# A change to a kernel

A Trainium2 kernel in raw Bass for eight cores. Each change is traced through the code before it is run; then its result is given, and at the end why.

## The inputs

From the reference program:

~~~python
D_MODEL = 1024
BATCH = 32
SEQ = 2048
DEPTH = 1
CHUNK = 64
LEFT_CHUNKS = 8
BAND = (LEFT_CHUNKS + 1) * CHUNK
MIX_W = D_MODEL
GROUP_W = MIX_W // 2
ATT_HEADS = 8
HEAD_DIM = GROUP_W // ATT_HEADS
CONV_GROUPS = 8
CONV_WIDTH = 3
MAX_REL = 128
IN_COLS = 8 * GROUP_W
LN_EPS = 1e-5
ALPHA = (2.0 * DEPTH) ** 0.25
BETA = (8.0 * DEPTH) ** -0.25
kernel_name = "hybrid_chunkattn_shortconv_deepnorm"
def setup_inputs(seed: int = 0) -> dict:
    key = jax.random.key(seed)
    ks = jax.random.split(key, 12)
    f32 = jnp.float32
    x = jax.random.normal(ks[0], (BATCH, SEQ, D_MODEL), f32)
    ln0_g = 1.0 + 0.01 * jax.random.normal(ks[1], (D_MODEL,), f32)
    ln0_b = 0.01 * jax.random.normal(ks[2], (D_MODEL,), f32)
    w_in = jax.random.normal(ks[3], (DEPTH, D_MODEL, IN_COLS), f32) * D_MODEL ** -0.5
    rel_bias = 0.1 * jax.random.normal(ks[4], (DEPTH, ATT_HEADS, 2 * MAX_REL + 1), f32)
    conv_w = jax.random.normal(ks[5], (DEPTH, CONV_WIDTH, GROUP_W), f32) * CONV_WIDTH ** -0.5
    conv_b = 0.01 * jax.random.normal(ks[6], (DEPTH, GROUP_W), f32)
    w_out = jax.random.normal(ks[7], (DEPTH, MIX_W, D_MODEL), f32) * (MIX_W ** -0.5) * BETA
    ln_g = 1.0 + 0.01 * jax.random.normal(ks[8], (DEPTH, D_MODEL), f32)
    ln_b = 0.01 * jax.random.normal(ks[9], (DEPTH, D_MODEL), f32)
    return {"x": x, "ln0_g": ln0_g, "ln0_b": ln0_b, "w_in": w_in, "rel_bias": rel_bias,
            "conv_w": conv_w, "conv_b": conv_b, "w_out": w_out, "ln_g": ln_g, "ln_b": ln_b}
~~~

## The kernel

This version passes the check below. Parts that the changes do not touch are left out, as marked.

~~~python
import numpy as np
import heapq
from contextlib import ExitStack
import concourse.bass as bass
import concourse.mybir as mybir
from concourse.bass_utils import run_bass_kernel_spmd
F32 = mybir.dt.float32
BF16 = mybir.dt.bfloat16
ALU = mybir.AluOpType
AF = mybir.ActivationFunctionType
N_CORES = 8
D = 1024
NCOLS = 4096
H = 8
DH = 64
NTB = 512
TPB = 4
LN_EPS = 1e-5
ALPHA = 2.0 ** 0.25
NSLOT = 10
ENGS = ("pe", "act", "dve", "pool", "sp")
LO = [max(0, 2 * j - 8) for j in range(8)]
HI = [min(7, 2 * j + 1) for j in range(8)]
NQ = [HI[j] - LO[j] + 1 for j in range(8)]
OFF = [64 * sum(NQ[:j]) for j in range(8)]
# ... lines 26 to 31 stand in the diff
    return 0.15 + n / 960.0 / rate
class Prog:
    def __init__(self):
        self.nodes = []
        self.res = {}
        self.keys = {}
    def _deps(self, reads, writes):
        deps = set()
        for r in reads:
            st = self.res.get(r)
            if st and st[0] is not None:
                deps.add(st[0])
        for w in writes:
            st = self.res.get(w)
            if st:
                if st[0] is not None:
                    deps.add(st[0])
                deps.update(st[1])
        return deps
    def _commit(self, n, reads, writes):
        for r in reads:
            self.res.setdefault(r, [None, set()])[1].add(n)
        for w in writes:
            self.res[w] = [n, set()]
    def _add(self, eng, fn, reads, writes, us, lat, key=None, mb=0.0):
        n = len(self.nodes)
        deps = self._deps(reads, writes)
        if key is not None:
            if key in self.keys:
                deps.add(self.keys[key])
            self.keys[key] = n
        self.nodes.append(dict(fn=fn, eng=eng, deps=sorted(deps), us=us, lat=lat, key=key, mb=mb, mark=False,
                               tag="%s<-%s" % (",".join(writes), ",".join(reads))))
# ... lines 65 to 88 stand in the diff
                gap = 0.0 if n["eng"] == "pe" and nd["eng"] == "pe" else nd["lat"] + LAT
                nd["alap"] = min(nd["alap"], n["alap"] - gap)
        left = [len(n["deps"]) for n in nodes]
        ready = [0.0] * len(nodes)
        free = {e: 0.0 for e in ENGS}
        avail = {e: [] for e in ENGS}
# ... lines 95 to 104 stand in the diff
            for e in ENGS:
                if e == "pe":
                    if pi < len(pe) and not left[pe[pi]]:
                        s = max(free[e], ready[pe[pi]])
                    else:
                        continue
                elif avail[e]:
                    s = max(free[e], min(ready[k] for k in avail[e]))
                else:
                    continue
                if best is None or s < best[0]:
                    best = (s, e)
            s, e = best
# ... lines 118 to 150 stand in the diff
            for k in self.order[e]:
                n = nodes[k]
                if e == "pool" and prev is not None:
                    n["deps"] = sorted(set(n["deps"]) | {prev})
                prev = k
                if n["key"] is not None:
                    cnt[n["key"]] = cnt.get(n["key"], 0) + 16
                    n["val"] = cnt[n["key"]]
                for d in n["deps"]:
                    if nodes[d]["key"] is None and not (e == "pe" and nodes[d]["eng"] == "pe"):
                        nodes[d]["mark"] = True
        for d in self.last[1]:
            if nodes[d]["key"] is None:
                nodes[d]["mark"] = True
        for e in ENGS:
            c = 0
            for k in self.order[e]:
                if nodes[k]["mark"]:
                    c += 1
                    nodes[k]["val"] = c
        esem = {e: es.enter_context(nc.semaphore("s_" + e)) for e in ENGS}
        dsem = {k: es.enter_context(nc.semaphore("d_" + k)) for k in cnt}
        stats = {e: [len(self.order[e]), 0] for e in ENGS}
        def wait(eng, e, deps, seen):
            need = {}
            for d in deps:
                n = nodes[d]
                if e == "pe" and n["eng"] == "pe":
                    continue
                k = ("d", n["key"]) if n["key"] is not None else ("e", n["eng"])
                need[k] = max(need.get(k, 0), n["val"])
            for k, v in need.items():
                if seen.get(k, 0) >= v:
                    continue
                seen[k] = v
                eng.wait_ge(esem[k[1]] if k[0] == "e" else dsem[k[1]], v)
                stats[e][1] += 1
        def run(e, eng):
            seen = {}
            for k in self.order[e]:
                n = nodes[k]
                wait(eng, e, n["deps"], seen)
                r = n["fn"](eng)
                if n["key"] is not None:
                    r.then_inc(dsem[n["key"]], 16)
                elif n["mark"]:
                    r.then_inc(esem[e], 1)
            if self.last[0] == e:
                wait(eng, e, self.last[1], seen)
        block = es.enter_context(nc.Block())
        @block.tensor
        def _(eng):
            run("pe", eng)
        @block.scalar
        def _(eng):
            run("act", eng)
        @block.vector
        def _(eng):
            run("dve", eng)
        @block.gpsimd
        def _(eng):
            run("pool", eng)
        @block.sync
        def _(eng):
            run("sp", eng)
        return stats
def build(nseq, seqlen):
    ntok = nseq * seqlen
    nbs = seqlen // NTB
    nblk = nseq * nbs
    nc = bass.Bass("TRN2", target_bir_lowering=False, dynamic_dma_scratch_size=512)
    es = ExitStack()
# ... lines 223 to 229 stand in the diff
    g1bc_d = din("g1bc", [128, D])
    b1bc_d = din("b1bc", [128, D])
    cst_d = din("cst", [128, 40])
    rtab_d = din("rtab", [128, 2048])
    out_d = nc.dram_tensor("out", [ntok, D], F32, kind="ExternalOutput").ap().rearrange(
        "(n p) d -> n p d", p=128)
    def sb(name, shape, dt):
        return es.enter_context(nc.sbuf_tensor(name, shape, dt))
    def ps(name, shape, dt):
        return es.enter_context(nc.psum_tensor(name, shape, dt))
    w_in_sb = sb("w_in_sb", [128, 8, NCOLS], BF16)
    w_out_sb = sb("w_out_sb", [128, 8, D], BF16)
    ag0 = sb("ag0", [128, D], F32)
    ab0 = sb("ab0", [128, D], F32)
    g1bc = sb("g1bc_sb", [128, D], F32)
    b1bc = sb("b1bc_sb", [128, D], F32)
    xs = sb("xs", [128, NSLOT, D], F32)
    xhb = sb("xhb", [128, 2, D], BF16)
    xnT = sb("xnT", [128, 2, 8, NTB], BF16)
    qT = sb("qT", [128, 4, NTB], BF16)
    kT = sb("kT", [128, 2, 4, NTB], BF16)
    vA_raw = sb("vA", [128, 2 * TPB * H * 65], BF16)
    vA = vA_raw[:, :].rearrange("p (s t h c) -> p s t h c", s=2, t=TPB, h=H)
    PT = sb("PT", [128, 2, PTW], BF16)
    etab = sb("etab", [128, H, 256], BF16)
    gate = sb("gate", [128, 2, TPB, 512], BF16)
    ytok = sb("ytok", [128, TPB, 512], BF16)
    pvs = sb("pvs", [128, 2, 2, 65], F32)
    yT = sb("yT", [128, 8, NTB], BF16)
    ubuf = sb("ubuf", [128, 2, NTB + 2], F32)
    acc = sb("acc", [128, NTB], F32)
    tz = sb("tz", [128, NTB], F32)
    tz2 = sb("tz2", [128, NTB], F32)
    halo = sb("halo", [128, 4, 2], F32)
    ident = sb("ident", [128, 128], BF16)
    cst = sb("cst_sb", [128, 40], F32)
    g0T = cst[:, 0:8]
    b0T = cst[:, 8:16]
    cwh = cst[:, 16:28]
    cbh = cst[:, 28:32]
    nrc = cst[:, 32:40]
    nhalf = sb("nhalf", [128, 1], F32)
    stats0 = sb("stats0", [128, 2 * TPB, 2, 6], F32)
# ... lines 273 to 280 stand in the diff
    ninv = sb("ninv", [128, 1], F32)
    NMM = 3
    mm = [ps("mm%d" % i, [128, 512], F32) for i in range(NMM)]
    mmb = [m[:, :].bitcast(BF16) for m in mm]
    sc = [ps("sc%d" % i, [128, 2, 512], F32) for i in range(2)]
    pv = ps("pv", [128, 2, 2, 65], F32)
    P = Prog()
    mmc = [0]
    def next_mm():
        i = mmc[0] % NMM
        mmc[0] += 1
        return i
    def slot_of(b, t):
        return (b * TPB + t) % NSLOT
    def load_tile(b, t):
# ... lines 296 to 304 stand in the diff
                                           channel_multiplier=1),
# ... lines 306 to 322 stand in the diff
                                              op0=ALU.mult), reads=["cst"], writes=["cw"])
    def scale_tab(v, nm):
# ... lines 325 to 361 stand in the diff
             writes=["v1_%d" % t for t in range(TPB)], us=0.25)
        if nblk > 2:
            for t in (0, 1):
                load_tile(2, t)
    def par(b, t):
        return (b % 2) * TPB + t
    def xh(b, t):
        if b == 0 and t >= 2:
            return ytok[:, 2 * (t - 2):2 * (t - 2) + 2, :].rearrange("p a c -> p (a c)"), "yh%d" % t
        return xhb[:, t % 2, :], "xhb%d" % (t % 2)
    def ln0_stats_k(b, t, k):
        s = slot_of(b, t)
        u = par(b, t)
        P.op("dve", lambda e: e.bn_stats(out=stats0[:, u, k, :], in_=xs[:, s, k * 512:(k + 1) * 512]),
             reads=["xs%d" % s], writes=["stats0_%d" % u], us=0.7)
    def ln0_aggr(b, t):
        u = par(b, t)
        P.op("dve", lambda e: e.bn_aggr(out=mv0[:, u, :], in_=stats0[:, u, :, :].rearrange("p a b -> p (a b)")),
             reads=["stats0_%d" % u], writes=["mv0_%d" % u], us=0.21)
        P.op("pool", lambda e: e.tensor_scalar(out=rstd0[:, u:u + 1], in0=mv0[:, u, 1:2], scalar1=LN_EPS,
                                               scalar2=None, op0=ALU.add),
             reads=["mv0_%d" % u], writes=["rstd0_%d" % u])
        P.op("pool", lambda e: e.tensor_tensor(out=rstd0[:, u:u + 1], in0=rstd0[:, u:u + 1],
                                               in1=nhalf[:, 0:1], op=ALU.pow),
             reads=["rstd0_%d" % u, "nhalf"], writes=["rstd0_%d" % u], us=0.57)
        if b <= 1:
            P.op("dve", lambda e: e.scalar_tensor_tensor(
                out=nmr0[:, t:t + 1], in0=mv0[:, u, 0:1], scalar=-1.0, in1=rstd0[:, u:u + 1],
                op0=ALU.mult, op1=ALU.mult),
                reads=["mv0_%d" % u, "rstd0_%d" % u], writes=["nmr0_%d" % t], us=0.17)
    def ln0_xhat(b, t):
        s = slot_of(b, t)
        u = par(b, t)
        v, vr = xh(b, t)
        P.op("act", lambda e: e.activation(out=v, in_=xs[:, s, :], func=AF.Identity,
                                           bias=nmr0[:, t:t + 1], scale=rstd0[:, u:u + 1]),
             reads=["xs%d" % s, "nmr0_%d" % t, "rstd0_%d" % u], writes=[vr], us=t_act(D, 2))
    def second_T(t):
        ln0_xhat(1, t)
        acts.add((1, t))
        v, vr = xh(1, t)
        P.dma("sp", lambda e: e.dma_start_transpose(out=xnT[:, 1, :, t * 128:(t + 1) * 128], in_=v),
              "tx%d" % t, reads=[vr], writes=["xnT1_%d" % t], mb=0.25, tr=True)
    def second_affine(kc):
        P.op("dve", lambda e: e.tensor_scalar(
# ... lines 407 to 412 stand in the diff
        v, vr = xh(b, t)
        acts.add((b, t))
        P.op("act", lambda e: e.activation(out=v, in_=xs[:, s, :], func=AF.Copy, scale=1.0 / ALPHA),
             reads=["xs%d" % s], writes=[vr], us=t_act(D))
        P.dma("sp", lambda e: e.dma_start_transpose(out=xnT[:, sl, :, t * 128:(t + 1) * 128], in_=v),
              "tx%d" % t, reads=[vr], writes=["xnT%d_%d" % (sl, t)], mb=0.25, tr=True)
    def affine(s, rs, tab, xres, rd):
        P.op("dve", lambda e: e.scalar_tensor_tensor(
            out=xs[:, s, :], in0=xs[:, s, :], scalar=rs, in1=tab[:], op0=ALU.mult, op1=ALU.add),
            reads=xres + rd, writes=xres, us=1.28)
    def ln0_res_a(b, t):
        s = slot_of(b, t)
        u = par(b, t)
        xr = ["xs%d" % s]
        P.op("dve", lambda e: e.scalar_tensor_tensor(
            out=xs[:, s, :], in0=xs[:, s, :], scalar=mv0[:, u, 0:1], in1=ag0[:],
            op0=ALU.subtract, op1=ALU.mult),
            reads=xr + ["mv0_%d" % u, "ag0"], writes=xr, us=1.28)
    def ln0_res_b(b, t):
        s = slot_of(b, t)
        u = par(b, t)
# ... lines 434 to 462 stand in the diff
        return (["xnT1k%d" % kc] if b == 1 else []) + ["xnT%d_%d" % (b % 2, tt) for tt in (range(TPB) if t is None else [t])]
    def wcol(c):
        if c < 8:
            return (c % 4) // 2 * 512 + c // 4 * 256 + c % 2 * 128
        return 2048 + c % 4 * 512 + {5: 0, 7: 128, 4: 256, 6: 384}[c // 4]
    def proj_fm(b, cc):
        sl = b % 2
        c0 = wcol(cc)
        i = next_mm()
        for kc in range(8):
# ... lines 473 to 479 stand in the diff
        sl = b % 2
        i = next_mm()
        for kc in range(8):
# ... lines 483 to 489 stand in the diff
        assert b == 0 or all((b, t) in acts for t in range(TPB))
        i = yield from proj_fm(b, p)
        P.op("act", lambda e, i=i: e.activation(out=qT[:, p, :], in_=mm[i][:, :], func=AF.Copy),
             reads=["mm%d" % i], writes=["qT%d" % p], us=t_act(512))
    def unit_k(b, p):
        i = yield from proj_fm(b, 4 + p)
        P.op("act", lambda e, i=i: e.activation(out=kT[:, b % 2, p, :], in_=mm[i][:, :], func=AF.Copy),
             reads=["mm%d" % i], writes=["kT%d_%d" % (b % 2, p)], us=t_act(512))
    def unit_v(b, t):
        sl = b % 2
        i = yield from proj_tm(b, t, 1024)
        P.op("act", lambda e, i=i: e.activation(
            out=vA[:, sl, t, :, 0:64], in_=mm[i][:, :].rearrange("p (h d) -> p h d", d=64),
            func=AF.Copy),
            reads=["mm%d" % i], writes=["v%d_%d" % (sl, t)], us=t_act(512))
    def unit_za(b, t):
        i = yield from proj_tm(b, t, 1536)
        P.op("act", lambda e, i=i: e.activation(out=tz[:], in_=mm[i][:, :], func=AF.Tanh, scale=0.5),
             reads=["mm%d" % i], writes=["tz"], us=t_act(512))
        P.op("dve", lambda e: e.scalar_tensor_tensor(
            out=gate[:, b % 2, t, :], in0=tz[:], scalar=1.0, in1=mm[i][:, :], op0=ALU.add, op1=ALU.mult),
            reads=["tz", "mm%d" % i], writes=["gate%d_%d" % (b % 2, t)], us=0.69)
    tzb = [(tz[:], ["tz"]), (tz2[:], ["tz2"])]
    yc_of = {}
    def unit_C(b, cc, first):
        i = yield from proj_fm(b, 20 + cc)
        P.op("act", lambda e, i=i: e.activation(out=ubuf[:, cc % 2, 2:NTB + 2], in_=mm[i][:, :], func=AF.Copy),
             reads=["mm%d" % i], writes=["u%d" % (cc % 2)], us=t_act(512))
# ... lines 518 to 542 left out
    def unit_h(b, cc, last=False):
        i = yield from proj_fm(b, 24 + cc)
        ur = "u%d" % (cc % 2)
        uhr = "uh%d" % (cc % 2)
        P.op("dve", lambda e, i=i: e.tensor_tensor(out=ubuf[:, cc % 2, 2:NTB + 2], in0=ubuf[:, cc % 2, 2:NTB + 2],
                                                   in1=mm[i][:, :], op=ALU.mult),
             reads=[ur, "mm%d" % i], writes=[ur], us=0.69)
        P.op("act", lambda e: e.activation(
            out=acc[:], in_=ubuf[:, cc % 2, 2:NTB + 2], func=AF.Identity, scale=cwh[:, 8 + cc:9 + cc],
            bias=cbh[:, cc:cc + 1]),
            reads=[ur, "cw"], writes=["acc"], us=t_act(512, 2))
        P.op("pool", lambda e: e.tensor_copy(out=halo[:, cc, :], in_=ubuf[:, cc % 2, NTB:NTB + 2]),
             reads=[ur], writes=["halo%d" % cc], us=0.3)
        def tap(k, off):
            P.op("dve", lambda e: e.scalar_tensor_tensor(
                out=acc[:], in0=ubuf[:, cc % 2, off:off + NTB], scalar=cwh[:, 4 * k + cc:4 * k + cc + 1], in1=acc[:],
                op0=ALU.mult, op1=ALU.add),
                reads=[ur, uhr, "cw", "acc"], writes=["acc"], us=0.75)
# ... lines 561 to 563 left out
            conv_fin(b, cc)
    def unit_O(b, t, hf):
        s = slot_of(b, t)
        xr_ = ["xs%d" % s]
        i = next_mm()
        for c in range(8):
            assert (yc_of[c - 4] if c >= 4 else yt_of[c // 2, t]) == b
            P.op("pe", lambda e, i=i, c=c: e.matmul(
                mm[i][:, :], lhsT=yT[:, c, t * 128:(t + 1) * 128],
                rhs=w_out_sb[:, c, hf * 512:(hf + 1) * 512], start=(c == 0), stop=(c == 7)),
# ... lines 574 to 595 stand in the diff
        n = b * TPB + t + NSLOT
        if n < ntok // 128:
            load_tile(n // TPB, n % TPB)
            ln0_tile(n // TPB, n % TPB)
            if n % TPB >= 2:
                ln0_act(n // TPB, n % TPB)
    def ln0_tile(b, t):
        ln0_stats_k(b, t, 0)
        ln0_stats_k(b, t, 1)
        ln0_aggr(b, t)
        ln0_res_a(b, t)
        ln0_res_b(b, t)
    def out_tile_a(b, t):
# ... lines 609 to 617 stand in the diff
        xr_ = ["xs%d" % s]
        affine(s, rstd1[:, t:t + 1], b1bc, xr_, ["rstd1_%d" % t, "b1bc"])
        P.dma("sp", lambda e: e.dma_start(out=out_d[n], in_=xs[:, s, :]), "st%d" % s, reads=xr_)
    ybuf = xnT[:, :, :, :].rearrange("p s k c -> p (s k c)").bitcast(F32).rearrange("p (t d) -> p t d", d=D)
    def unit_O_last(b, t, hf):
        s = slot_of(b, t)
        xr_ = ["xs%d" % s]
        i = next_mm()
        order = (4, 5, 6, 0, 1, 2, 3, 7)
        for n, c in enumerate(order):
            assert (yc_of[c - 4] if c >= 4 else yt_of[c // 2, t]) == b
            P.op("pe", lambda e, i=i, c=c, n=n: e.matmul(
                mm[i][:, :], lhsT=yT[:, c, t * 128:(t + 1) * 128],
                rhs=w_out_sb[:, c, hf * 512:(hf + 1) * 512], start=(n == 0), stop=(n == 7)),
                reads=["w_out%d" % c, ("yT%d_%d" % (c // 2, t)) if c < 4 else "yT%d" % c],
                writes=["mm%d" % i], us=0.2157)
            yield
        P.op("dve", lambda e, i=i: e.scalar_tensor_tensor(
            out=xs[:, s, hf * 512:(hf + 1) * 512], in0=xs[:, s, hf * 512:(hf + 1) * 512], scalar=1.0,
            in1=mm[i][:, :], op0=ALU.mult, op1=ALU.add, accum_out=sums[:, t, hf:hf + 1]),
            reads=xr_ + ["mm%d" % i], writes=xr_ + ["sum%d_%d" % (t, hf)], us=0.8)
        if hf == 1:
            ln1_last(b, t)
    def ln1_last(b, t):
        s = slot_of(b, t)
        n = b * TPB + t
        xr_ = ["xs%d" % s]
        yr = ["y%d" % t]
        P.op("dve", lambda e: e.scalar_tensor_tensor(
            out=sums[:, t, 2:3], in0=sums[:, t, 0:1], scalar=sums[:, t, 1:2], in1=ninv[:, 0:1],
            op0=ALU.add, op1=ALU.mult),
            reads=["sum%d_0" % t, "sum%d_1" % t, "ninv"], writes=["nm%d" % t], us=0.16)
        P.op("act", lambda e: e.activation(
            out=xhb[:, t % 2, :], in_=xs[:, s, :], func=AF.Square, bias=sums[:, t, 2:3], scale=1.0,
            accum_out=sums[:, t, 3:4]),
# ... lines 653 to 662 left out
        def second():
            P.op("dve", lambda e: e.scalar_tensor_tensor(
                out=xs[:, s, 0:512], in0=ybuf[:, t, 0:512], scalar=rstd1[:, t:t + 1], in1=b1bc[:, 0:512],
                op0=ALU.mult, op1=ALU.add),
                reads=yr + ["rstd1_%d" % t, "b1bc"], writes=["xa%d" % s], us=0.7)
            P.dma("sp", lambda e: e.dma_start(out=out_d[n][:, 0:512], in_=xs[:, s, 0:512]), "sta%d" % t,
                  reads=["xa%d" % s], mb=0.25)
        P.op("act", lambda e: e.activation(
            out=ybuf[:, t, 512:D], in_=ybuf[:, t, 512:D], func=AF.Copy, scale=rstd1[:, t:t + 1]),
            reads=yr + ["rstd1_%d" % t], writes=["yb%d" % t], us=t_act(512, 1))
        P.op("pool", lambda e: e.tensor_tensor(
            out=xs[:, s, 512:D], in0=ybuf[:, t, 512:D], in1=b1bc[:, 512:D], op=ALU.add),
            reads=["yb%d" % t, "b1bc"], writes=["xb%d" % s], us=1.3)
        P.dma("sp", lambda e: e.dma_start(out=out_d[n][:, 512:D], in_=xs[:, s, 512:D]), "stb%d" % t,
              reads=["xb%d" % s], mb=0.25)
        second()
    BATCH = [[(0, 1), (2,)], [(3,), (4,)], [(5,), (6, 7)]]
    def qk_batch(b, pair, nb, has_prev):
# ... lines 681 to 684 left out
        ends = []
        for x, grp in enumerate(BATCH[nb]):
            if not has_prev and grp[0] < 4:
                continue
            coff = 0
            for j in grp:
                n = NQ[j] * 64
                ks = sl if j >= 4 else 1 - sl
                kt = j % 4
                for hh in range(2):
                    P.op("pe", lambda e, x=x, n=n, coff=coff, ks=ks, kt=kt, hh=hh, j=j: e.matmul(
                        sc[x][:, hh, coff:coff + n],
# ... lines 697 to 703 stand in the diff
            j0 = grp[0]
            P.op("act", lambda e, x=x, j0=j0, w=w: e.activation(
                out=PT[:, :, OFF[j0]:OFF[j0] + w], in_=sc[x][:, :, 0:w], func=AF.Exp, scale=0.125),
                reads=["sc%d" % x], writes=["PT%d" % j for j in grp], us=t_act(2 * w))
            if 3 in grp or 1 in grp:
                c0 = OFF[0] + 64 if 1 in grp else OFF[2] + 5 * 64
                st = OFF[1] + 192 - c0 if 1 in grp else OFF[3] + 7 * 64 - c0
                P.op("pool", lambda e, c0=c0, st=st: e.memset(
                    PT[0:64, :, c0:c0 + 2 * st].rearrange("p h (a c) -> p h a c", c=st)[:, :, :, 0:64], 0.0),
                    writes=["PT%d" % j for j in ((0, 1) if 1 in grp else (2, 3))], us=0.3)
# ... lines 714 to 717 left out
    def near_bias(pair, j):
# ... lines 719 to 722 left out
        c0 = (q0 - 2 * j + 8) * 64
        P.op("dve", lambda e: e.tensor_tensor(
            out=PT[:, :, a0:a0 + n], in0=PT[:, :, a0:a0 + n],
            in1=etab[:, 2 * pair:2 * pair + 2, c0:c0 + n], op=ALU.mult),
            reads=["PT%d" % j, "etab"], writes=["PT%d" % j], us=t_dve(2 * n, 2.0))
    def pv_tile(b, pair, t, has_prev):
        sl = b % 2
        items = [j for j in range(t, t + 5) if has_prev or j >= 4]
        for hh in range(2):
            for idx, j in enumerate(items):
# ... lines 733 to 745 left out
    def pv_norm(b, pair, tp):
        g = pair // 2
        eng = "pool"
# ... lines 749 to 779 left out
    def at(pos, fn):
# ... lines 781 to 809 left out
    def block(b):
        has_prev = (b % nbs) != 0
        nxt = b + 1 if b + 1 < nblk else None
        first = not has_prev
        V = [unit_v(b, t) for t in range(TPB)]
        O = [unit_O(b - 1, t, hf) for t in range(TPB) for hf in range(2)] if b else []
# ... lines 816 to 823 left out
        if nxt is None:
            units = V + O + conv[0] + conv[1] + conv[2] + [unit_C(b, 3, first), unit_h(b, 3, True), unit_zc(b, 3), unit_B(b, 3, True)]
        elif b:
            units = V[0:2] + O[0:4] + V[2:4] + O[4:8]
        else:
            units = V
# ... lines 830 to 836 left out
        S = 8 * nu / 12.0 if nxt is not None else 8 * (nu - 3) / 12.35
# ... lines 838 to 878 left out
    for b in range(nblk):
        block(b)
    run_units([unit_O_last(nblk - 1, t, hf) for t in range(TPB) for hf in range(2)])
    drain()
    P.wait_all("sp", [n % s for s in range(NSLOT) for n in ("xs%d", "xa%d", "xb%d")])
# ... lines 884 to 886 left out
    stats["est"] = round(P.span, 1)
    es.close()
    return nc, stats
def _host_layout(ln0_g, ln0_b, w_in, rel_bias, conv_w, conv_b, w_out, ln_g, ln_b):
    f = np.float32
    kp = np.arange(128)[:, None, None]
    c = np.arange(4)[None, :, None]
    i = np.arange(64)[None, None, :]
    dist = (c - kp // 64) * 64 + i - (kp % 64)
    idx = np.clip(dist, -128, 128) + 128
    rb = np.asarray(rel_bias[0], f)
    rtab = np.ascontiguousarray(rb[:, idx].reshape(8, 128, 256).transpose(1, 0, 2)).reshape(128, 2048)
    rc = np.broadcast_to(rb[:, 256].reshape(1, 8), (128, 8))
    cw = np.asarray(conv_w[0], f).reshape(3, 4, 128).transpose(2, 0, 1).reshape(128, 12)
    cb = np.asarray(conv_b[0], f).reshape(4, 128).T
    cst = np.concatenate([np.asarray(ln0_g, f).reshape(8, 128).T, np.asarray(ln0_b, f).reshape(8, 128).T,
                          cw, cb, rc], axis=1)
    w = np.asarray(w_in[0], f)
    blk = lambda c: w[:, c * 128:(c + 1) * 128]
    order = [0, 1, 4, 5, 2, 3, 6, 7] + list(range(8, 16))
# ... lines 907 to 913 stand in the diff
        "w_out": np.ascontiguousarray(np.asarray(w_out[0], f)),
        "g0bc": bc(ln0_g), "b0bc": bc(ln0_b), "g1bc": bc(ln_g[0]), "b1bc": bc(ln_b[0]),
        "cst": np.ascontiguousarray(cst), "rtab": rtab,
    }
def kernel(x, ln0_g, ln0_b, w_in, rel_bias, conv_w, conv_b, w_out, ln_g, ln_b):
    x = np.asarray(x, np.float32)
    bsz, seqlen, d = x.shape
    nseq = bsz // N_CORES
    nc, _ = build(nseq, seqlen)
    shared = _host_layout(ln0_g, ln0_b, w_in, rel_bias, conv_w, conv_b, w_out, ln_g, ln_b)
    in_maps = []
    for c in range(N_CORES):
        m = dict(shared)
        m["x"] = np.ascontiguousarray(x[c * nseq:(c + 1) * nseq].reshape(nseq * seqlen, d))
        in_maps.append(m)
    res = run_bass_kernel_spmd(nc, in_maps, core_ids=list(range(N_CORES)))
    outs = [np.asarray(r["out"], np.float32).reshape(nseq, seqlen, d) for r in res.results]
    return np.concatenate(outs, axis=0)
~~~

## The check

Each version is built for the chip and then run in the instruction-level simulator with its race detector on. The run must end, and the outputs must be finite and agree with the reference within bounds. A version can fail by a data race, a semaphore race, a deadlock, NaN or inf, wrong values, a read of memory that it has not written, or a refusal by the build. The simulator fills memory that was never written with NaN and refuses most reads of bytes that still belong to an earlier tile.

## Change 1, to the kernel above

~~~diff
--- before.py
+++ after.py
@@ -26,6 +26,9 @@
 PTW = 64 * sum(NQ)
 LAT = 0.1
 DMA_MB = 0.3
+PASSES = 3
+EARLY = 10.0
+BACKLOG = 4.0
 def t_act(n, ptr=0):
     return 0.165 + 0.00083 * n + 0.115 * ptr
 def t_dve(n, rate=1.0):
@@ -65,24 +68,31 @@
         self._commit(n, reads, writes)
     def op(self, eng, fn, reads=(), writes=(), us=0.2):
         self._add(eng, fn, reads, writes, us, us + (0.17 if eng == "pe" else 0.0))
+    def any_op(self, choices, reads=(), writes=()):
+        us = max(c[1] for c in choices.values())
+        self._add(None, None, reads, writes, us, us)
+        self.nodes[-1]["choices"] = choices
     def dma(self, eng, fn, key, reads=(), writes=(), mb=0.5, tr=False):
         us = 1.15 if tr else 0.36
         self._add(eng, fn, reads, writes, us, 2.2 if tr else 1.7 + mb / DMA_MB, key, -mb if tr else mb)
     def wait_all(self, eng, names):
         self.last = (eng, sorted(self._deps((), names)))
-    def schedule(self, start):
+    def schedule(self, start, plan=None):
         nodes = self.nodes
         t = start
         for n in nodes:
-            n["alap"] = 1e9
             if n["eng"] == "pe":
                 n["alap"] = t
                 t += n["us"]
             else:
-                n["alap"] = t + 60.0
+                n["alap"] = 1e9
+            n["at"] = t
         succ = [[] for _ in nodes]
         for k in range(len(nodes) - 1, -1, -1):
             n = nodes[k]
+            if not succ[k]:
+                n["alap"] = min(n["alap"], n["at"] + 60.0)
+            n["alap"] -= n.get("early", 0.0)
             for d in n["deps"]:
                 succ[d].append(k)
                 nd = nodes[d]
@@ -95,10 +105,32 @@
         pe = [k for k, n in enumerate(nodes) if n["eng"] == "pe"]
         pi = 0
         order = {e: [] for e in ENGS}
+        took = [None] * len(nodes)
+        start_at = [0.0] * len(nodes)
         dmaq = 2.0
+        behind = 0.0
+        nxt = {e: 0 for e in ENGS}
+        def release(k):
+            n = nodes[k]
+            for e in (n["choices"] if n["eng"] is None else (n["eng"],)):
+                if e != "pe":
+                    avail[e].append(k)
+        def cost(k, e):
+            n = nodes[k]
+            return n["choices"][e][1] if n["eng"] is None else n["us"]
+        def urgent(e, s):
+            order_e, times = plan[0][e], plan[1]
+            while nxt[e] < len(order_e) and took[order_e[nxt[e]]] is not None:
+                nxt[e] += 1
+            out = []
+            for k in order_e[nxt[e]:nxt[e] + 16]:
+                if took[k] is None and not (not left[k] and ready[k] <= s + 1e-6):
+                    r = ready[k] if not left[k] else times[k] + max(0.0, plan[2] * 0.0)
+                    out.append((k, r))
+            return out
         for k, n in enumerate(nodes):
             if not left[k] and n["eng"] != "pe":
-                avail[n["eng"]].append(k)
+                release(k)
         done = 0
         while done < len(nodes):
             best = None
@@ -118,33 +150,67 @@
             if e == "pe":
                 k = pe[pi]
                 pi += 1
+                behind = s - nodes[k]["alap"]
             else:
-                k = min((k for k in avail[e] if ready[k] <= s + 1e-6), key=lambda k: (nodes[k]["alap"], k))
-                avail[e].remove(k)
+                cand = sorted((k for k in avail[e] if ready[k] <= s + 1e-6), key=lambda k: (nodes[k]["alap"], k))
+                if e == "sp" and dmaq - s > BACKLOG:
+                    cand = [k for k in cand if nodes[k]["mb"] < 0.0]
+                    if not cand:
+                        free[e] = min(s + 0.3, dmaq - BACKLOG)
+                        continue
+                k = cand[0]
+                if plan is not None and e != "sp":
+                    k = None
+                    ur = urgent(e, s)
+                    for c in cand:
+                        end = s + cost(c, e)
+                        if not any(r < end - 0.02 and nodes[u]["alap"] < nodes[c]["alap"]
+                                   and end > max(r, nodes[u]["alap"] + behind) + 0.05 for u, r in ur):
+                            k = c
+                            break
+                    if k is None:
+                        later = [r for u, r in ur if r > s + 1e-6]
+                        free[e] = min(later) if later else s + 0.05
+                        continue
+                for x in (nodes[k]["choices"] if nodes[k]["eng"] is None else (e,)):
+                    avail[x].remove(k)
             n = nodes[k]
-            free[e] = s + n["us"]
-            end = s + n["lat"]
+            took[k] = e
+            start_at[k] = s
+            us = cost(k, e)
+            free[e] = s + us
+            end = s + (us if n["eng"] is None else n["lat"])
             if n["mb"] > 0:
                 dmaq = max(dmaq, s + 0.9) + n["mb"] / DMA_MB
                 end = dmaq + 1.2
             elif n["mb"] < 0:
                 end = max(dmaq, s + 1.15) + 1.0
                 dmaq = max(dmaq, s + 0.15) - n["mb"] * 1.2 / DMA_MB
-            n["start"] = s
             n["end"] = end
             order[e].append(k)
             done += 1
             for m in succ[k]:
-                ne = nodes[m]["eng"]
-                ready[m] = max(ready[m], s if e == "pe" and ne == "pe" else end + LAT)
+                ready[m] = max(ready[m], s if e == "pe" and nodes[m]["eng"] == "pe" else end + LAT)
                 left[m] -= 1
-                if not left[m] and ne != "pe":
-                    avail[ne].append(m)
+                if not left[m] and nodes[m]["eng"] != "pe":
+                    release(m)
         self.order = order
+        self.took = took
         self.span = max(n["end"] for n in nodes)
+        return order, start_at, behind
     def emit(self, nc, es, start):
-        self.schedule(start)
         nodes = self.nodes
+        plan = self.schedule(start)
+        best = None
+        for _ in range(PASSES):
+            plan = self.schedule(start, plan)
+            if best is None or self.span < best[0]:
+                best = (self.span, self.order, self.took, plan[1])
+        self.span, self.order, took, self.start_at = best
+        for k, n in enumerate(nodes):
+            if n["eng"] is None:
+                n["eng"] = took[k]
+                n["fn"] = n["choices"][took[k]][0]
         cnt = {}
         for e in ENGS:
             prev = None
@@ -223,7 +289,7 @@
     def din(name, shape):
         return nc.dram_tensor(name, shape, F32, kind="ExternalInput").ap()
     x_d = din("x", [ntok, D]).rearrange("(n p) d -> n p d", p=128)
-    w_in_d = din("w_in", [8, 4, 128, 1024])
+    w_in_d = din("w_in", [32, 128, 1024])
     w_out_d = din("w_out", [D, D])
     g0bc_d = din("g0bc", [128, D])
     b0bc_d = din("b0bc", [128, D])
@@ -273,8 +339,6 @@
     mv0 = sb("mv0", [128, 2 * TPB, 2], F32)
     rstd0 = sb("rstd0", [128, 2 * TPB], F32)
     nmr0 = sb("nmr0", [128, TPB], F32)
-    stats1 = sb("stats1", [128, TPB, 2, 6], F32)
-    mv1 = sb("mv1", [128, TPB, 2], F32)
     rstd1 = sb("rstd1", [128, TPB], F32)
     rden = sb("rden", [128, 2, 2], F32)
     sums = sb("sums", [128, TPB, 4], F32)
@@ -296,9 +360,10 @@
         n = b * TPB + t
         s = slot_of(b, t)
         P.dma("sp", lambda e: e.dma_start(out=xs[:, s, :], in_=x_d[n]), "xl%d" % s, writes=["xs%d" % s])
-    for t in range(TPB):
+    load_tile(0, 0)
+    P.dma("sp", lambda e: e.dma_start(out=cst[:], in_=cst_d), "cst", writes=["cst"], mb=0.02)
+    for t in range(1, TPB):
         load_tile(0, t)
-    P.dma("sp", lambda e: e.dma_start(out=cst[:], in_=cst_d), "cst", writes=["cst"], mb=0.02)
     P.op("pool", lambda e: e.memset(ident[:], 0.0), writes=["ident"])
     P.op("pool", lambda e: e.affine_select(out=ident[:], in_=ident[:], pattern=[[-1, 128]],
                                            compare_op=ALU.not_equal, fill=1.0, base=0,
@@ -306,17 +371,21 @@
          reads=["ident"], writes=["ident"])
     P.op("pool", lambda e: e.memset(ninv[:], -1.0 / D), writes=["ninv"])
     P.op("pool", lambda e: e.memset(nhalf[:], -0.5), writes=["nhalf"])
-    vres = ["v%d_%d" % (s, t) for s in range(2) for t in range(TPB)]
-    P.op("dve", lambda e: e.memset(vA_raw[:], 2.0), writes=vres, us=3.5)
+    P.op("act", lambda e: e.activation(out=sums[:, 0, 0:1], in_=nhalf[:], func=AF.Exp),
+         reads=["nhalf"], writes=["sum0_0"], us=1.5)
+    P.op("pool", lambda e: e.memset(vA[:, 0, :, :, 64:65], 2.0),
+         writes=["v0_%d" % t for t in range(TPB)], us=0.25)
+    xn1 = ["xnT1_%d" % t for t in range(TPB)]
     def build_etab():
-        rtab_sb = xs[:, 6:8, :].rearrange("p a d -> p (a d)")
+        rtab_sb = xnT[:, 1, :, :].rearrange("p k c -> p (k c)").bitcast(F32)
+        P.dma("sp", lambda e: e.dma_start(out=rtab_sb, in_=rtab_d), "rtab", writes=xn1, mb=1.0)
         P.op("dve", lambda e: e.tensor_scalar(out=cst[:, 32:40], in0=cst[:, 32:40], scalar1=-1.0, scalar2=None,
                                               op0=ALU.mult), reads=["cst"], writes=["nrc"])
         for h in range(H):
             P.op("act", lambda e, h=h: e.activation(
                 out=etab[:, h, :], in_=rtab_sb[:, h * 256:(h + 1) * 256], func=AF.Exp,
                 bias=nrc[:, h:h + 1], scale=1.0),
-                reads=["xs6", "xs7", "nrc"], writes=["etab"], us=t_act(256, 1))
+                reads=xn1 + ["nrc"], writes=["etab"], us=t_act(256, 1))
         P.op("pool", lambda e: e.memset(etab[64:128, :, 0:64], 0.0), writes=["etab"], us=0.5)
     def scale_consts():
         P.op("dve", lambda e: e.tensor_scalar(out=cst[:, 16:32], in0=cst[:, 16:32], scalar1=0.5, scalar2=None,
@@ -325,37 +394,37 @@
         P.op("act", lambda e: e.activation(out=v[:], in_=v[:], func=AF.Copy, scale=ALPHA),
              reads=[nm], writes=[nm], us=t_act(D))
     vA1_f = vA_raw[:, TPB * H * 65:TPB * H * 65 + 2048].bitcast(F32)
-    early = [(xs[:, 4, :], ["xs4"]), (xs[:, 5, :], ["xs5"]), (xs[:, 8, :], ["xs8"]), (xs[:, 9, :], ["xs9"]),
-             (g1bc[:], ["g1bc"]), (b1bc[:], ["b1bc"]), (vA1_f, ["v1_%d" % t for t in range(TPB)])]
-    late_bufs = early[2:]
+    stage = [(xs[:, i, :], ["xs%d" % i]) for i in range(4, 10)] + [
+        (g1bc[:], ["g1bc"]), (b1bc[:], ["b1bc"]), (vA1_f, ["v1_%d" % t for t in range(TPB)])]
     nbuf = [0]
     def cast_w(bufs, src, dst, res):
         buf, br = bufs[nbuf[0] % len(bufs)]
         nbuf[0] += 1
         P.dma("sp", lambda e: e.dma_start(out=buf, in_=src), "ws_" + br[0], writes=br)
-        v = buf.rearrange("p (a c) -> p a c", c=512) if len(dst.shape) == 3 else buf
-        P.op("pool", lambda e: e.tensor_copy(out=dst, in_=v), reads=br, writes=[res], us=1.1)
+        v = buf.rearrange("p (a c) -> p a c", c=128) if len(dst.shape) == 3 else buf
+        P.any_op({"pool": (lambda e: e.tensor_copy(out=dst, in_=v), 1.25),
+                  "act": (lambda e: e.activation(out=dst, in_=v, func=AF.Copy), 1.05)}, reads=br, writes=[res])
     def load_tab(dst, src, res, scaled=False):
         P.dma("sp", lambda e: e.dma_start(out=dst[:], in_=src), "tab_" + res, writes=[res])
+        P.nodes[-1]["early"] = EARLY if scaled else 0.0
         if scaled:
             scale_tab(dst, res)
     def weight_stream():
-        for g in (0, 1, 3, 2, 4, 5, 6, 7):
-            for k in range(4):
-                cast_w(early if g in (0, 1, 3) else late_bufs, w_in_d[g, k],
-                       w_in_sb[:, 2 * k:2 * k + 2, g * 512:(g + 1) * 512], "w_in%d_%d" % (g, k))
-            if g == 1:
-                P.dma("sp", lambda e: e.dma_start(out=xs[:, 6:8, :].rearrange("p a d -> p (a d)"), in_=rtab_d),
-                      "rtab", writes=["xs6", "xs7"], mb=1.0)
-                build_etab()
-            if g == 3:
+        build_etab()
+        units = [0, 2, 1, 3, 4, 6, 5, 7] + list(range(12, 16)) + list(range(8, 12)) + list(range(16, 32))
+        bufs = stage
+        for n, u in enumerate(units):
+            if n == 20:
+                bufs = stage[4:]
+            if n == 24:
+                if nblk > 1:
+                    for t in range(TPB):
+                        load_tile(1, t)
                 load_tab(ag0, g0bc_d, "ag0", True)
                 load_tab(ab0, b0bc_d, "ab0", True)
-            if g in (4, 5) and nblk > 1:
-                for t in (0, 1):
-                    load_tile(1, 2 * (g - 4) + t)
+            cast_w(bufs, w_in_d[u], w_in_sb[:, :, u * 128:(u + 1) * 128], "w_in%d" % u)
         for kc in range(8):
-            cast_w(late_bufs, w_out_d[kc * 128:(kc + 1) * 128, :], w_out_sb[:, kc, :], "w_out%d" % kc)
+            cast_w(bufs, w_out_d[kc * 128:(kc + 1) * 128, :], w_out_sb[:, kc, :], "w_out%d" % kc)
         load_tab(g1bc, g1bc_d, "g1bc")
         load_tab(b1bc, b1bc_d, "b1bc")
         P.op("pool", lambda e: e.memset(vA[:, 1, :, :, 64:65], 2.0),
@@ -407,6 +476,7 @@
             out=xnT[:, 1, kc, :], in0=xnT[:, 1, kc, :], scalar1=g0T[:, kc:kc + 1], scalar2=b0T[:, kc:kc + 1],
             op0=ALU.mult, op1=ALU.add),
             reads=["cst"] + ["xnT1_%d" % t for t in range(TPB)], writes=["xnT1k%d" % kc], us=0.4)
+        P.nodes[-1]["early"] = 6.0 - 0.4 * kc
     def ln0_act(b, t):
         s = slot_of(b, t)
         sl = b % 2
@@ -434,29 +504,29 @@
         xr = ["xs%d" % s]
         affine(s, rstd0[:, u:u + 1], ab0, xr, ["rstd0_%d" % u, "ab0"])
     def first_T():
-        for kp in range(4):
-            i = next_mm()
-            for kk in range(2):
-                kc = 2 * kp + kk
-                for t in range(TPB):
-                    v, vr = xh(0, t)
-                    P.op("pe", lambda e, i=i, kc=kc, kk=kk, t=t, v=v: e.transpose(
-                        mmb[i][:, kk * 512 + t * 128: kk * 512 + (t + 1) * 128],
-                        v[:, kc * 128:(kc + 1) * 128], ident[:]),
-                        reads=[vr, "ident"], writes=["mm%d" % i], us=0.1)
-            for kk in range(2):
-                kc = 2 * kp + kk
-                src = mmb[i][:, kk * 512:(kk + 1) * 512]
-                if kp % 2 == 0:
-                    P.op("act", lambda e, src=src, kc=kc: e.activation(
-                        out=xnT[:, 0, kc, :], in_=src, func=AF.Identity,
-                        bias=b0T[:, kc:kc + 1], scale=g0T[:, kc:kc + 1]),
-                        reads=["mm%d" % i, "cst"], writes=["xnTk%d" % kc], us=0.65)
-                else:
-                    P.op("dve", lambda e, src=src, kc=kc: e.tensor_scalar(
-                        out=xnT[:, 0, kc, :], in0=src, scalar1=g0T[:, kc:kc + 1], scalar2=b0T[:, kc:kc + 1],
-                        op0=ALU.mult, op1=ALU.add),
-                        reads=["mm%d" % i, "cst"], writes=["xnTk%d" % kc], us=0.65)
+        bank = [sc[kp // 2][:, kp % 2, :].bitcast(BF16) for kp in range(4)]
+        def warm(n):
+            for _ in range(n):
+                P.op("pe", lambda e: e.matmul(pv[:, :, :, :].rearrange("p a b c -> p (a b c)")[:, 0:128],
+                                              lhsT=ident[:], rhs=ident[:], start=True, stop=True),
+                     reads=["ident"], writes=["pv"], us=0.11)
+        for t in range(TPB):
+            v, vr = xh(0, t)
+            for kc in range(8):
+                P.op("pe", lambda e, kc=kc, t=t, v=v: e.transpose(
+                    bank[kc // 2][:, kc % 2 * 512 + t * 128: kc % 2 * 512 + (t + 1) * 128],
+                    v[:, kc * 128:(kc + 1) * 128], ident[:]),
+                    reads=[vr, "ident"], writes=["tb%d" % (kc // 2)], us=0.1)
+            warm({1: 12, 2: 8}.get(t, 0))
+        for kc in range(8):
+            src = bank[kc // 2][:, kc % 2 * 512:kc % 2 * 512 + 512]
+            P.any_op({"act": (lambda e, src=src, kc=kc: e.activation(
+                          out=xnT[:, 0, kc, :], in_=src, func=AF.Identity,
+                          bias=b0T[:, kc:kc + 1], scale=g0T[:, kc:kc + 1]), 0.77),
+                      "dve": (lambda e, src=src, kc=kc: e.tensor_scalar(
+                          out=xnT[:, 0, kc, :], in0=src, scalar1=g0T[:, kc:kc + 1], scalar2=b0T[:, kc:kc + 1],
+                          op0=ALU.mult, op1=ALU.add), 0.54)},
+                     reads=["tb%d" % (kc // 2), "cst", "sc%d" % (kc // 4)], writes=["xnTk%d" % kc])
     def xr(b, kc, t=None):
         if b == 0:
             return ["xnTk%d" % kc]
@@ -473,7 +543,7 @@
             P.op("pe", lambda e, i=i, kc=kc: e.matmul(
                 mm[i][:, :], lhsT=w_in_sb[:, kc, c0:c0 + 128], rhs=xnT[:, sl, kc, :],
                 start=(kc == 0), stop=(kc == 7)),
-                reads=["w_in%d_%d" % (c0 // 512, kc // 2)] + xr(b, kc), writes=["mm%d" % i], us=0.2157)
+                reads=["w_in%d" % (c0 // 128)] + xr(b, kc), writes=["mm%d" % i], us=0.2157)
             yield
         return i
     def proj_tm(b, t, c0):
@@ -483,7 +553,7 @@
             P.op("pe", lambda e, i=i, kc=kc, t=t, c0=c0: e.matmul(
                 mm[i][:, :], lhsT=xnT[:, sl, kc, t * 128:(t + 1) * 128], rhs=w_in_sb[:, kc, c0:c0 + 512],
                 start=(kc == 0), stop=(kc == 7)),
-                reads=["w_in%d_%d" % (c0 // 512, kc // 2)] + xr(b, kc, t), writes=["mm%d" % i], us=0.2157)
+                reads=["w_in%d" % (c0 // 128 + k) for k in range(4)] + xr(b, kc, t), writes=["mm%d" % i], us=0.2157)
             yield
         return i
     def unit_q(b, p):
@@ -574,22 +644,29 @@
                 reads=["w_out%d" % c, ("yT%d_%d" % (c // 2, t)) if c < 4 else "yT%d" % c],
                 writes=["mm%d" % i], us=0.2157)
             yield
-        P.op("dve", lambda e, i=i: e.tensor_tensor(
-            out=xs[:, s, hf * 512:(hf + 1) * 512], in0=xs[:, s, hf * 512:(hf + 1) * 512],
-            in1=mm[i][:, :], op=ALU.add),
-            reads=xr_ + ["mm%d" % i], writes=xr_, us=0.69)
-        P.op("dve", lambda e: e.bn_stats(out=stats1[:, t, hf, :], in_=xs[:, s, hf * 512:(hf + 1) * 512]),
-             reads=xr_, writes=["stats1_%d" % t], us=0.7)
+        P.op("dve", lambda e, i=i: e.scalar_tensor_tensor(
+            out=xs[:, s, hf * 512:(hf + 1) * 512], in0=xs[:, s, hf * 512:(hf + 1) * 512], scalar=1.0,
+            in1=mm[i][:, :], op0=ALU.mult, op1=ALU.add, accum_out=sums[:, t, hf:hf + 1]),
+            reads=xr_ + ["mm%d" % i], writes=xr_ + ["sum%d_%d" % (t, hf)], us=0.77)
         if hf == 1:
-            P.op("dve", lambda e: e.bn_aggr(out=mv1[:, t, :], in_=stats1[:, t, :, :].rearrange("p a b -> p (a b)")),
-                 reads=["stats1_%d" % t], writes=["mv1_%d" % t], us=0.21)
-            P.op("pool", lambda e: e.tensor_scalar(out=rstd1[:, t:t + 1], in0=mv1[:, t, 1:2], scalar1=LN_EPS,
-                                                   scalar2=None, op0=ALU.add),
-                 reads=["mv1_%d" % t], writes=["rstd1_%d" % t])
-            P.op("pool", lambda e: e.tensor_tensor(out=rstd1[:, t:t + 1], in0=rstd1[:, t:t + 1],
-                                                   in1=nhalf[:, 0:1], op=ALU.pow),
-                 reads=["rstd1_%d" % t, "nhalf"], writes=["rstd1_%d" % t], us=0.57)
+            ln1_stats(t, s)
             out_tile(b, t)
+    def ln1_stats(t, s):
+        xr_ = ["xs%d" % s]
+        P.op("dve", lambda e: e.scalar_tensor_tensor(
+            out=sums[:, t, 2:3], in0=sums[:, t, 0:1], scalar=sums[:, t, 1:2], in1=ninv[:, 0:1],
+            op0=ALU.add, op1=ALU.mult),
+            reads=["sum%d_0" % t, "sum%d_1" % t, "ninv"], writes=["nm%d" % t], us=0.2)
+        P.op("act", lambda e: e.activation(
+            out=xhb[:, t % 2, :], in_=xs[:, s, :], func=AF.Square, bias=sums[:, t, 2:3], scale=1.0,
+            accum_out=sums[:, t, 3:4]),
+            reads=xr_ + ["nm%d" % t], writes=["xhb%d" % (t % 2), "ssq%d" % t], us=1.35)
+        P.op("pool", lambda e: e.tensor_scalar(
+            out=rstd1[:, t:t + 1], in0=sums[:, t, 3:4], scalar1=1.0 / D, scalar2=LN_EPS, op0=ALU.mult, op1=ALU.add),
+            reads=["ssq%d" % t], writes=["rstd1_%d" % t])
+        P.op("pool", lambda e: e.tensor_tensor(out=rstd1[:, t:t + 1], in0=rstd1[:, t:t + 1],
+                                               in1=nhalf[:, 0:1], op=ALU.pow),
+             reads=["rstd1_%d" % t, "nhalf"], writes=["rstd1_%d" % t], us=0.57)
     def out_tile(b, t):
         out_tile_a(b, t)
         out_tile_b(b, t)
@@ -609,9 +686,9 @@
         s = slot_of(b, t)
         xr_ = ["xs%d" % s]
         P.op("dve", lambda e: e.scalar_tensor_tensor(
-            out=xs[:, s, :], in0=xs[:, s, :], scalar=mv1[:, t, 0:1], in1=g1bc[:],
-            op0=ALU.subtract, op1=ALU.mult),
-            reads=xr_ + ["mv1_%d" % t, "g1bc"], writes=xr_, us=1.28)
+            out=xs[:, s, :], in0=xs[:, s, :], scalar=sums[:, t, 2:3], in1=g1bc[:],
+            op0=ALU.add, op1=ALU.mult),
+            reads=xr_ + ["nm%d" % t, "g1bc"], writes=xr_, us=1.28)
     def out_tile_b(b, t):
         s = slot_of(b, t)
         n = b * TPB + t
@@ -697,7 +774,7 @@
                         lhsT=kT[64 * hh:64 * hh + 64, ks, pair, kt * 128:(kt + 1) * 128],
                         rhs=qT[64 * hh:64 * hh + 64, pair, LO[j] * 64:(HI[j] + 1) * 64], start=True, stop=True),
                         reads=["kT%d_%d" % (ks, pair), "qT%d" % pair], writes=["sc%d" % x],
-                        us=n / 2400.0 + 0.002 if hh else (0.194 if coff == 0 else 0.004))
+                        us=n / 2400.0 + 0.002 if hh else (0.194 if not ends and coff == 0 else 0.004))
                 coff += n
             ends.append((x, grp, coff))
         for x, grp, w in ends:
@@ -907,7 +984,7 @@
     for cc in range(4):
         order += [20 + cc, 28 + cc, 16 + cc, 24 + cc]
     wp = np.concatenate([blk(c) for c in order], axis=1)
-    wp = wp.reshape(4, 2, 128, 8, 512).transpose(3, 0, 2, 1, 4).reshape(8, 4, 128, 1024)
+    wp = wp.reshape(8, 128, 32, 128).transpose(2, 1, 0, 3).reshape(32, 128, 1024)
     bc = lambda v: np.ascontiguousarray(np.broadcast_to(np.asarray(v, f).reshape(1, D), (128, D)))
     return {
         "w_in": np.ascontiguousarray(wp),
~~~

### Trace

1. The hunks in order.
- Constants `PASSES`, `EARLY`, `BACKLOG`: scheduling only.
- `any_op`: a node whose engine is chosen in `schedule`.
- `schedule`/`emit`: new priorities, `urgent`, four passes, engine fixed from `took`.
- `w_in_d` becomes [32,128,1024]; `stats1` and `mv1` removed.
- `cst` load moved earlier; whole-`vA_raw` memset replaced by a column-64 memset of slot 0; a dummy Exp into `sums[:,0,0:1]`.
- `rtab` staged in `xnT[:,1]`; `stage` list, `cast_w` on pool or act, new `weight_stream`.
- `early` on `second_affine`.
- `first_T`: transposes into the four banks of `sc[0]`, `sc[1]` under names `tb0..tb3`; warm matmuls into `pv`; evacuation by act or dve.
- Projection reads renamed `w_in%d`.
- `unit_O`, `ln1_stats`, `out_tile_a`: LN1 from `sums`, with `xhb` as scratch.
- One `us` estimate; host layout of `wp`.

2. Scheduler. Can it stall for ever? On sp, `free[e] = min(s + 0.3, dmaq - BACKLOG)` exceeds s because the branch needs `dmaq - s > BACKLOG`. Elsewhere a candidate is refused only if some r < end - 0.02, and the fallback `s + 0.05` advances time. A stale plan time r ≤ s refuses c only for an untaken u with smaller alap. A dependency always has alap no larger than its consumer's, so the untaken node of least alap is never refused. `best` takes `order` and `took` from one pass, and `n["eng"]` is set before the marks are computed, so waits use the chosen engine.

3. Weight layout. `wp.reshape(8,128,32,128).transpose(2,1,0,3)` gives unit u = [p, kc, c] = wp[kc*128+p, u*128+c]. The destination `w_in_sb[:, :, u*128:(u+1)*128]` is [128,8,128], and the source view `c=128` is [128,8,128]. `units` holds 0..7, 12..15, 8..11, 16..31: all 32. `proj_tm` with c0=1024 reads `w_in8..11`, with 1536 `w_in12..15`. Every name has a writer.

4. Staging. For n=0..19 the nine buffers rotate, xs4..xs9 last used at n=18 (xs4), 19 (xs5), 11..14 (xs6..xs9). From n=20 `stage[4:]` is xs8, xs9, g1bc, b1bc, vA1_f. `load_tile(1,t)` at n=24 writes slots 4..7, and its write of `xs4..xs7` depends on the cast readers. `load_tile(2,0..1)` into slots 8, 9 and `load_tab(g1bc)` are traced after the last cast, under the same names. The act copy fp32 to bf16 from SBUF to SBUF is legal.

5. `vA`. Slot 0 column 64 is set by the new memset and slot 1 column 64 after staging under `v1_*`. `unit_v` writes columns 0:64, so all 65 columns have a writer. The PV lines are left out.

6. `rtab` in `xnT[:,1]`: 8×512 bf16 = 8192 bytes = 2048 fp32, matching `rtab_d`. The DMA writes `xnT1_0..3`, the eight Exp read those names, and `second_T` writes `xnT1_t`, so it waits for the Exp readers. This requires `weight_stream()` to be traced before `second_T`; the call sites are left out.

7. LN1. `sums[:,t,2]` = (s0+s1)·(−1/D) = −mean. Square with that bias accumulates Σ(x−mean)², and rstd = (ssq/D+eps)^−0.5. `out_tile_a` forms (x−mean)·g1, and `affine` applies rstd and b1. The rewrite of `xs` waits for the Square, a reader of `xs%d`. The scratch write takes the name `xhb%d`, which orders it against the transposing DMA that reads `vr`. The dummy Exp writes `sum0_0`, the name `unit_O` later writes. All closed by name.

8. `first_T`, producer side. `sc[i]` is [128,2,512] fp32, two banks, so `bank[kp]` is one bank of 1024 bf16. With t as the outer loop, the last writer of `tb0` is t=3, kc=1; of `tb3`, t=3, kc=7. The evacuation of kc reads `tb(kc//2)`, so it starts after the final write to its own bank, while PE is still writing other banks. The later QK matmuls write `sc%d` and wait for readers of `"sc%d" % (kc // 4)`: kc 0..3 → sc0, kc 4..7 → sc1, which matches `kp // 2`. The warm matmuls write 128 of 260 columns of `pv` under `pv`, in another bank.

9. `first_T`, consumer side. kc=0 reads `bank[0][:, 0:512]` and kc=1 reads `bank[0][:, 512:1024]`: the same 2 KiB bank, all 128 partitions. The removed code chose the engine by `kp % 2`, so both halves of a bank went to one engine. Now each kc is a separate `any_op` over act and dve. Does anything order kc=0 against kc=1? Both only read `tb0`, `cst`, `sc0`, and they write `xnTk0` and `xnTk1`. `_deps` links a read only to the last writer, so no edge joins two readers.

10. Which engines are picked? kc=0 and kc=1 share the same dependencies and so the same `ready`. `release` puts both in `avail["act"]` and `avail["dve"]`. In the engine loop act comes first and wins the tie; its candidates sort by alap, and `xnTk0` is needed first by the projection, so act takes kc=0 for 0.77 µs. Dve, if free at the same s, takes kc=1. Then dve is free at +0.54 and takes kc=2, and act at +0.77 takes kc=3, while kc=2 runs until +1.08: bank 1 is split as well. Competing casts on act could shift this, but these eight nodes feed the first matmul and carry low alap. All four pairs staying on one engine would need dve or act to be busy throughout.

11. Could other waits order a split pair? Act waits on `s_pe` and `d_cst`, dve the same. No printed dependency makes dve wait on an `s_act` value at or past kc=0 before kc=1, directly or through another engine. The Trainium skill, "PSUM — Partial Sum Buffer", states that ScalarE and VectorE touching one bank and quadrant at once collide, read against read included and at disjoint columns too, and that readers get wrong data. The split pair is such a conflict.

12. Build. SBUF shrinks by `stats1` and `mv1`. PSUM stays 3+4+1 = 8 banks. The `accum_out` forms are those of `unit_O_last` and `ln1_last`, with one PSUM input on dve. Semaphore keys grow by about two `ws_` names.

13. Weighing. Layout, staging, `rtab` and LN1 close by name and arithmetic. The open fault is the pair of unordered reads of one `sc` bank by act and dve in `first_T`, met in the first block before any projection. It depends on the engine assignment, which step 10 makes very likely to split a pair. The remaining doubt is whether the detector reports read against read. The forecast is a PSUM bank conflict.

Verdict before the run: it fails with a data race (chance of passing: 27 in 100).

### Result

The version failed with a data race.

~~~text
PsumBankConflict: PSUM bank conflict (core 0): DVE READ(sc0) and the earlier Activation READ(sc0) both use PSUM bank 3, partitions 0-31, and nothing orders them: the earlier instruction is Activation instruction #7 and engine DVE is only synchronized with Activation instructions through #6.
Prior Instruction I-9738 : ACT Activation out=[dt.bfloat16@xnT_set:[[8192, 128], [1, 512]]] in=[dt.bfloat16@sc0_set:[[2048, 128], [1, 512]], dt.float32@cst_sb_set+8:[[40, 128], [1, 1]], dt.float32@cst_sb_set:[[40, 128], [1, 1]], 0] func=ActivationFunctionType.Identity  update:S[s_act]++1
Current Instruction I-12258 : DVE TensorScalarPtr out=[dt.bfloat16@xnT_set+512:[[8192, 128], [1, 512]]] in=[dt.bfloat16@sc0_set+512:[[2048, 128], [1, 512]], dt.float32@cst_sb_set+1:[[40, 128], [1, 1]], dt.float32@cst_sb_set+9:[[40, 128], [1, 1]]] op0=AluOpType.mult reverse0=False op1=AluOpType.add reverse1=False apply_transpose=False is_tensor_scalar_addr=False is_scalar_tensor_tensor=False is_tensor_tensor_scan=False negate_second_output=False  update:S[s_dve]++1
~~~

## Trying a fix

Steps 9 to 11 found this. Activation #7 reads `sc0_set` from 0 (kc=0), DVE from +512 (kc=1), both in bank 3; DVE is synchronized only through #6. A repair must order each pair. Writing `tb%d` too adds that edge and keeps the engine choice.

~~~diff
--- before.py
+++ after.py
@@ -527,5 +527,6 @@
                           out=xnT[:, 0, kc, :], in0=src, scalar1=g0T[:, kc:kc + 1], scalar2=b0T[:, kc:kc + 1],
                           op0=ALU.mult, op1=ALU.add), 0.54)},
-                     reads=["tb%d" % (kc // 2), "cst", "sc%d" % (kc // 4)], writes=["xnTk%d" % kc])
+                     reads=["tb%d" % (kc // 2), "cst", "sc%d" % (kc // 4)],
+                     writes=["xnTk%d" % kc, "tb%d" % (kc // 2)])
     def xr(b, kc, t=None):
         if b == 0:
~~~

The odd kc now depends on the even kc of its bank, so `emit` makes it wait for that instruction on either engine, which itself waited for PE. The four banks stay independent, and `sc%d` still holds QK back until all reads end. No memory or semaphore is added. The new edges shift the schedule, and left-out consumers or a fault hidden behind the first block remain the doubt. Chance of passing: 80 in 100.

The patched version passed the check.

The patched version was not run on a chip. The extra `tb%d` write cures the fault: the odd kc now waits for the even kc of its bank, whichever engines are chosen. It gives up only the overlap of two evacuations of one bank; different banks can still overlap. "A repair must order each pair" is too strong, since two reads that never share a bank need no order.

## Why change 1 failed

The rule is that of the Trainium skill, "PSUM — Partial Sum Buffer": ScalarE and VectorE on one bank and quadrant collide, reads and disjoint columns included. Before the change `if kp % 2 == 0` sent both halves of a bank to one engine. If the reads overlap, a chip raises the error and mostly returns wrong data (not run).

The trace in hindsight. Step 9 decided the case and holds, and step 11 supplied the rule.

The result settles step 13's doubt: the detector reports read against read. It also confirms step 10's estimate that act takes kc=0 and dve kc=1. That estimate rested on assumed free engines, and its claim that kc=2 and kc=3 split too is not shown by the message.

Step 5 set aside left-out PV lines and step 6 rested on left-out call sites; the patched version leaves both places unchanged and passed. The trace named no second fault, and the run showed none.

To carry over. When a change lets a scheduler choose between ScalarE and VectorE for PSUM accesses, list which accesses share a bank and quadrant, and check that each such pair that can land on two engines is ordered. A tracker that links reads only to writers adds no edge between two readers of one bank, so it can leave them unordered.
